# Transformer layer: two feed-forward blocks around an mLSTM and S5 mixer

A Trainium2 kernel in Tile, and a series of changes to it. Each change is traced through the code, then its result is given.

The kernel runs a feed-forward block, a mixer and a second feed-forward block over 256 tokens of width 2048. Every large matmul works on operands split into a rounded F32R part and a remainder. `weights` keeps a short queue of fetched weight chunks, each loaded on the SP queue, rounded on ScalarE and subtracted on VectorE. The mixer computes an mLSTM, whose heads are normalised and gated by `oth`, and an S5 scan over eight groups `j`, whose parts are queued in `self.bg`. PSUM is divided between the `acc` pool with four banks and the `tp` pool with four banks. Hooks set by `after` place smaller pieces of work between the weight steps, and Tile derives the waits from the tiles that each instruction touches.

## The inputs

The reference program's inputs, by name, type and shape:

~~~text
x: float32 [1, 256, 2048]
ffn1_norm: float32 [1, 2048]
ffn1_w1: float32 [1, 2048, 5632]
ffn1_w3: float32 [1, 2048, 5632]
ffn1_w2: float32 [1, 5632, 2048]
mix_norm: float32 [1, 2048]
w_in: float32 [1, 2048, 4104]
conv_w: float32 [1, 4, 1024]
conv_b: float32 [1, 1024]
b_i: float32 [1, 4]
b_f: float32 [1, 4]
mlstm_norm: float32 [1, 1024]
lam_re: float32 [1, 64, 64]
lam_im: float32 [1, 64, 64]
log_dt: float32 [1, 64]
b_re: float32 [1, 64, 64, 16]
b_im: float32 [1, 64, 64, 16]
c_re: float32 [1, 64, 16, 64]
c_im: float32 [1, 64, 16, 64]
d_skip: float32 [1, 64, 16]
w_glu: float32 [1, 1024, 1024]
b_glu: float32 [1, 1024]
w_out: float32 [1, 2048, 2048]
ffn2_norm: float32 [1, 2048]
ffn2_w1: float32 [1, 2048, 5632]
ffn2_w3: float32 [1, 2048, 5632]
ffn2_w2: float32 [1, 5632, 2048]
final_norm: float32 [2048]
~~~

## The kernel

This version passes the check below. Parts that the changes do not touch are left out, as marked.

~~~python
from contextlib import ExitStack
import concourse.bass as bass
import concourse.tile as tile
from concourse import mybir
from concourse._compat import with_exitstack
from concourse.masks import make_identity
F32 = mybir.dt.float32
F32R = mybir.dt.float32r
AF = mybir.ActivationFunctionType
ALU = mybir.AluOpType
AX = mybir.AxisListType
PSUM = bass.MemoryType.PSUM
DRAM = bass.MemoryType.DRAM
P = 128
S = 256
TT = S // P
D = 2048
DFF = 5632
KD = D // P
NC = 512
KK = 2
FCH = DFF // NC
HALVES = (6, 5)
H = 4
DV = 256
L = 64
NCK = S // L
QK0, V0, O0, U0 = 0, 1024, 2048, 3080
GATE0 = 3072
GW = 36
NPAIR = 32
NJ = 8
HC = S // 2
EPS = 1e-6
S5_RATE = 0.69
AHEAD = 2
WIDE = 1088
WARM = 8
MORE_WARM = 4
MAGIC = 12582912.0
LOG2E = 1.4426950408889634
LN2_HI, LN2_LO = 0.693359375, -2.12194440054690583e-4
INV2PI = 0.15915494309189535
TWO_PI = 6.283185307179586476925286766559
def _two_pi_parts():
    import math
    parts, rest = [], TWO_PI
    for bits in (8, 8, 8):
        e = math.floor(math.log2(abs(rest)))
        step = 2.0 ** (e - bits + 1)
        part = math.trunc(rest / step) * step
        parts.append(part)
        rest -= part
    parts.append(rest + 2.4492935982947064e-16)
    return parts
class _Layer:
    def __init__(self, ctx, tc, a, out):
        self.ctx, self.tc, self.nc, self.a, self.out = ctx, tc, tc.nc, a, out
        self.hooks = []
        self.bg = []
        self.rate = 1
        self.credit = 0
        self.steps = self.plan()
        self.ahead = []
    def pool(self, name, bufs=1, space=None, ctx=None):
        kw = {"space": space} if space is not None else {}
        if space is None:
            kw["reuse_waits"] = "tile"
        return (ctx or self.ctx).enter_context(self.tc.tile_pool(name=name, bufs=bufs, **kw))
    def after(self, steps, fn):
        self.hooks.append([steps, fn])
    def tick(self):
# ... lines 73 to 84 left out
    def drain_bg(self):
        while self.bg:
            self.bg.pop(0)()
    def bank(self):
        return self.tp.tile([P, 512], F32, name="tpb")
    def pair(self):
        return [self.acc.tile([P, 512], F32, name="accb") for _ in range(TT)]
    def plan(self):
        steps = []
        def add(name, ks, c0, n=NC):
            steps.extend((name, k, KK, c0, n) for k in ks[::KK])
        def ffn(l):
            c0 = 0
            for n in HALVES:
                for c in range(c0, c0 + n):
                    add(f"ffn{l}_w1", range(KD), c * NC)
                    add(f"ffn{l}_w3", range(KD), c * NC)
                for o in range(3 if l == 2 and c0 else 4):
                    add(f"ffn{l}_w2", range(4 * c0, 4 * (c0 + n)), o * NC)
                c0 += n
# ... lines 105 to 122 left out
        return steps
    def weights(self, name, k, kk, c0, n):
        while self.steps and len(self.ahead) <= AHEAD:
            step = self.steps.pop(0)
            self.ahead.append((step, self.fetch(*step)))
        step, w = self.ahead.pop(0)
        assert step == (name, k, kk, c0, n), (step, name, k, kk, c0, n)
        return w
    def fetch(self, name, k, kk, c0, n):
        nc = self.nc
        view = self.wview(name)
        raw = self.wraw.tile([P, KK * NC], F32, name="wraw")[:, :kk * n]
        nc.sync.dma_start(out=raw.rearrange("p (k n) -> p k n", n=n), in_=view[:, k:k + kk, c0:c0 + n])
        hi = self.whi.tile([P, KK * NC], F32R, name="whi")[:, :kk * n]
        nc.scalar.copy(hi, raw)
        lo = self.wlo.tile([P, KK * NC], F32R, name="wlo")[:, :kk * n]
        nc.vector.tensor_sub(lo, raw, hi.bitcast(F32))
        return hi.rearrange("p (k n) -> p k n", n=n), lo.rearrange("p (k n) -> p k n", n=n)
    def step_tok(self, acc, xs, part, w, n, first, last):
# ... lines 142 to 152 left out
        for t, x, wt in todo:
            left.pop(0)
            nc.tensor.matmul(acc[t][:, :n], lhsT=x, rhs=wt, start=first and t not in seen,
                             stop=last and t not in left)
            seen.add(t)
    def gemm_tok(self, acc, xs, view, ks, c0, n, first=True, last=True):
        for i in range(0, len(ks), KK):
            part = ks[i:i + KK]
            w = self.weights(view, part[0][1], len(part), c0, n)
            self.step_tok(acc, xs, part, w, n, first and i == 0, last and i + KK >= len(ks))
            self.tick()
    def start(self, acc, view, gain):
        W = lambda i: self.weights(view, i * KK, KK, 0, NC)
        M = lambda i, w: self.step_tok(acc, self.xs, [(i * KK, 0), (i * KK + 1, 0)], w, NC, i == 0, i == 7)
        T = lambda c, halves=(0, 1): self.transpose_x(c, gain, halves)
        ET = mybir.EngineType
        with self.tc.manual_schedule(engines={ET.PE, ET.Activation, ET.DVE}):
            self.load_x(0)
            T(0, (0,))
            self.ahead.append((self.steps[0], self.fetch(*self.steps.pop(0))))
            T(0, (1,))
            self.warm(MORE_WARM)
            self.ahead.append((self.steps[0], self.fetch(*self.steps.pop(0))))
            self.load_x(1)
            for i in range(8):
                M(i, W(i))
                if i % 2 == 0 and i < 6:
                    T(i // 2 + 1)
                if i % 2 == 0 and i < 4:
                    self.load_x(i // 2 + 2)
                if i >= 4:
                    self.sumsq(i - 4)
        self.finish_rstd()
    def gemm_ch(self, acc, xs, view, nk, c0):
        nc = self.nc
        for k0 in range(0, nk, KK):
            wh, wl = self.weights(view, k0, KK, c0, NC)
            kw = dict(skip_group_check=True)
            o = lambda nt: acc[nt // 2][:, (nt % 2) * S:(nt % 2 + 1) * S]
            ns = lambda nt: slice(nt * P, (nt + 1) * P)
            for kk in range(KK):
                xh, xl = xs(k0 + kk)
                for nt in range(4):
                    st = k0 + kk == 0 and nt % 2 == 0
                    nc.tensor.matmul(o(nt), lhsT=wh[:, kk, ns(nt)], rhs=xh, start=st, stop=False, **kw)
                    nc.tensor.matmul(o(nt), lhsT=wh[:, kk, ns(nt)], rhs=xl, start=False, stop=False, **kw)
            for kk in range(KK):
                xh, xl = xs(k0 + kk)
                sp = k0 + kk == nk - 1
                for nt in range(4):
                    nc.tensor.matmul(o(nt), lhsT=wl[:, kk, ns(nt)], rhs=xh, start=False, stop=sp, **kw)
            self.tick()
    def wview(self, name):
        return self.a[name][0].rearrange("(k p) n -> p k n", p=P)
    def setup(self):
        nc = self.nc
        self.const = self.pool("const")
        self.xp = self.pool("xp")
        self.xTp = self.pool("xTp")
        self.wraw = self.pool("wrawp", 4)
        self.whi = self.pool("whip", 3)
        self.wlo = self.pool("wlop", 3)
        self.small = self.pool("small", 2)
        self.junkp = self.pool("junkp", 1)
        self.s5p = self.pool("s5p", 2)
        self.dram = self.ctx.enter_context(self.tc.tile_pool(name="s5dram", bufs=1, space=DRAM))
        self.acc = self.ctx.enter_context(self.tc.tile_pool(name="acc", bufs=4, space=PSUM))
        self.tp = self.ctx.enter_context(self.tc.tile_pool(name="tp", bufs=4, space=PSUM))
        c = self.const
        self.x = [self.xp.tile([P, TT, NC], F32, name=f"x{i}") for i in range(4)]
        xin = self.a["x"][0].rearrange("(t p) n -> p t n", p=P)
        vec0 = self.s5p.tile([KD, P], F32, name="vec0", tag="s5k0")
        nc.sync.dma_start(out=vec0, in_=self.a["ffn1_norm"][0].rearrange("(k p) -> k p", p=P))
        self.load_x = lambda i, a=0, b=NC: nc.sync.dma_start(out=self.x[i][:, :, a:b],
                                                             in_=xin[:, :, i * NC + a:i * NC + b])
        idle = self.junkp.tile([P, NC + 112], F32, name="junk")[:, :NC]
# ... lines 229 to 231 left out
        self.ident = c.tile([P, P], F32, name="ident")
        make_identity(nc, self.ident)
        self.ones = c.tile([P, P], F32, name="ones")
        nc.vector.memset(self.ones, 1.0)
        nc.scalar.activation(self.ones[:, 0:1], self.ones[:, 0:1], AF.Square)
        self.mhalf = c.tile([P, 72], F32, name="mhalf")[:, :8]
        nc.vector.memset(self.mhalf, -0.5)
        self.cols0 = c.tile([P, KD], F32, name="cols0")
# ... lines 240 to 243 left out
        vecs = self.s5p.tile([rows, P], F32, name="vecs", tag="s5k0")
# ... lines 245 to 258 left out
        self.cols = c.tile([P, rows], F32, name="cols")
        def late():
            b = self.bank()
            nc.tensor.transpose(b[:, :rows], vecs, self.ident[:rows, :rows])
            nc.vector.tensor_copy(self.cols, b[:, :rows])
            w = where["b_glu"]
            nc.vector.tensor_scalar(self.cols[:, w:w + 8], self.cols[:, w:w + 8], 0.5, None, op0=ALU.mult)
            w = where["mlstm_norm"]
            nc.vector.tensor_scalar(self.cols[:, w:w + 8], self.cols[:, w:w + 8], 0.5, None, op0=ALU.mult)
        self.after(6, late)
        self.col = lambda name, i: self.cols[:, where[name] + i:where[name] + i + 1]
        self.gcol = c.tile([GW, 1], F32, name="gcol")
# ... lines 271 to 273 left out
        self.wgr = c.tile([P, KD, 2 * H], F32, name="wgr")
    def warm(self, n):
        b = self.bank()
        for i in range(n):
            self.tc.keep_in_program_order(self.nc.tensor.matmul(
                b, lhsT=self.idle[:, :P], rhs=self.idle, start=True, stop=True))
    def new_xT(self):
        self.xh = [None] * 4
        self.xl = [None] * 4
        self.ss = self.small.tile([P, TT, 5], F32, name="ss")
    def square(self, dst, src):
        junk = self.junkp.tile([P, NC], F32, name="junk")[:, :src.shape[-1]]
        return self.nc.scalar.activation(junk, src, AF.Square, accum_out=dst)
    def sumsq(self, c):
        for t in range(TT):
            self.square(self.ss[:, t, c:c + 1], self.x[c][:, t, :])
    def transpose_x(self, c, gain, halves=(0, 1)):
        nc = self.nc
        if halves[0] == 0:
            self.xh[c] = self.xTp.tile([P, 4, S], F32R, name=f"xh{c}")
            self.xl[c] = self.xTp.tile([P, 4, S], F32R, name=f"xl{c}")
        xh, xl = self.xh[c], self.xl[c]
        for half in halves:
            b = self.bank()
            for i in range(2):
                kt = half * 2 + i
                for t in range(TT):
                    o = i * S + t * P
                    nc.tensor.transpose(b[:, o:o + P], self.x[c][:, t, kt * P:(kt + 1) * P], self.ident)
            for i in range(2):
                kt = half * 2 + i
                g = gain(c * 4 + kt)
                src = b[:, i * S:(i + 1) * S]
                nc.scalar.activation(xh[:, kt, :], src, AF.Copy, scale=g)
            for i in range(2):
                kt = half * 2 + i
                g = gain(c * 4 + kt)
                src = b[:, i * S:(i + 1) * S]
                nc.vector.scalar_tensor_tensor(xl[:, kt, :], src, g, xh[:, kt, :].bitcast(F32),
                                               op0=ALU.mult, op1=ALU.subtract)
    def xs(self, k):
        return self.xh[k // 4][:, k % 4, :], self.xl[k // 4][:, k % 4, :]
    def finish_rstd(self):
        nc = self.nc
        tot = self.small.tile([P, TT], F32, name="tot")
        nc.vector.tensor_reduce(tot, self.ss[:, :, 0:4], op=ALU.add, axis=AX.X)
        ms = self.small.tile([P, TT], F32, name="ms")
        nc.vector.tensor_scalar(ms, tot, 1.0 / D, EPS, op0=ALU.mult, op1=ALU.add)
        rstd = self.small.tile([P, TT], F32, name="rstd")
        nc.gpsimd.tensor_tensor(rstd, ms, self.mhalf[:, :TT], op=ALU.pow)
        self.rstd = rstd
    def ffn(self, l, chunk_done):
        nc = self.nc
        w1, w3, w2 = (f"ffn{l}_{n}" for n in ("w1", "w3", "w2"))
        with ExitStack() as ctx:
# ... lines 329 to 332 left out
            for hi_, n in enumerate(HALVES):
                gs = []
                self.rate = self.ffn1_rate if l == 1 else 1
                for c in range(n):
# ... lines 337 to 344 left out
                    for t in range(TT):
                        s.append(fp.tile([P, NC], F32, name=f"s{t}"))
# ... lines 347 to 352 left out
                    gh = gp.tile([P, 4, S], F32R, name="gh")
                    gl = gp.tile([P, 4, S], F32R, name="gl")
# ... lines 355 to 370 left out
    def tail(self, w2, gs, c0):
        nc = self.nc
        V = nc.vector
# ... lines 374 to 376 left out
        for half in range(2):
            col = c * NC + half * W
            ws = []
            for i, k0 in enumerate(range(0, n, 4)):
                raw = self.wraw.tile([P, KK * NC], F32, name="wraw")
                nc.sync.dma_start(out=raw.rearrange("p (k n) -> p k n", n=W),
                                  in_=self.wview(w2)[:, c0 * 4 + k0:c0 * 4 + k0 + 4, col:col + W])
                if half and i < 4:
                    hi = self.xTp.tile([P, 4, S], F32R, name=f"xh{i}").rearrange("p k n -> p (k n)")
                    lo = self.xTp.tile([P, 4, S], F32R, name=f"xl{i}").rearrange("p k n -> p (k n)")
                else:
                    hi = self.whi.tile([P, KK * NC], F32R, name="whi")
                    lo = self.wlo.tile([P, KK * NC], F32R, name="wlo")
# ... lines 390 to 403 left out
        for t in range(TT):
# ... lines 405 to 409 left out
            tot = self.small.tile([P, 1], F32, name=f"ftot{t}")
            V.tensor_reduce(tot, self.ss[:, t, :], op=ALU.add, axis=AX.X)
            V.tensor_scalar(tot, tot, 1.0 / D, EPS, op0=ALU.mult, op1=ALU.add)
            r = self.small.tile([P, 1], F32, name=f"frstd{t}")
# ... lines 414 to 449 left out
    def ffn_ctx(self, l, ctx):
        if l == 1:
            self.s5_params(ctx)
        else:
            nc = self.nc
            fn = self.pool("fnp", ctx=ctx).tile([P, D], F32, name="fn")
            nc.scalar.dma_start(out=fn, in_=self.a["final_norm"].partition_broadcast(P))
            self.fn = fn
    def s5_params(self, ctx):
# ... lines 459 to 461 left out
        V, G = nc.vector, nc.gpsimd
        n = [0]
        def T(w=NPAIR, dt=F32):
            n[0] += 1
            return sp.tile([P, w], dt, name=f"sp{n[0]}")
        lamrow = sp.tile([NPAIR, 2, P], F32, name="lamrow")
        ldrow = sp.tile([1, 64], F32, name="ldrow")
        braw = [sp.tile([P, NPAIR, 16], F32, name=f"braw{i}") for i in range(2)]
        craw = [sp.tile([P, NJ, 64], F32, name=f"craw{i}") for i in range(2)]
        tasks = self.bg
        def load(**kw):
            tasks.append(lambda: nc.gpsimd.dma_start(**kw))
# ... lines 474 to 486 left out
        maskh = sp.tile([P, 2], F32, name="maskh")
        maskg = sp.tile([P, 2], F32, name="maskg")
        maskq = sp.tile([P, 4], F32, name="maskq")
# ... lines 490 to 523 left out
        def f_dt():
            exp_parts(ld, em1, s1, s2)
            V.scalar_tensor_tensor(dt_, em1, 1.0, s1.bitcast(F32), op0=ALU.add, op1=ALU.mult)
            V.tensor_tensor(dt_, dt_, s2.bitcast(F32), op=ALU.mult)
        tasks.append(f_dt)
        s1b, s2b, em1b = T(dt=I32), T(dt=I32), T()
        def f_ea():
            V.tensor_tensor(ar, lr, dt_, op=ALU.mult)
            exp_parts(ar, em1b, s1b, s2b)
            V.tensor_tensor(sc, s1b.bitcast(F32), s2b.bitcast(F32), op=ALU.mult)
            V.scalar_tensor_tensor(ea, em1b, 1.0, s1b.bitcast(F32), op0=ALU.add, op1=ALU.mult)
            V.tensor_tensor(ea, ea, s2b.bitcast(F32), op=ALU.mult)
            V.tensor_tensor(eam1, em1b, sc, op=ALU.mult)
            V.scalar_tensor_tensor(eam1, sc, -1.0, eam1, op0=ALU.add, op1=ALU.add)
        tasks.append(f_ea)
        NA = 8 * NPAIR
# ... lines 540 to 542 left out
        def f_ang():
            V.tensor_tensor(av[:, 0, :], li, dt_, op=ALU.mult)
            for m in range(1, 8):
                V.tensor_scalar(av[:, m, :], av[:, 0, :], float(2 ** m), None, op0=ALU.mult)
            V.tensor_scalar(nn, ang, INV2PI, MAGIC, op0=ALU.mult, op1=ALU.add)
            V.tensor_scalar(nn, nn, MAGIC, None, op0=ALU.subtract)
            for part in _two_pi_parts():
                V.scalar_tensor_tensor(ang, nn, -part, ang, op0=ALU.mult, op1=ALU.add)
            V.tensor_scalar(ang, ang, 0.5, None, op0=ALU.mult)
            V.tensor_tensor(h2, ang, ang, op=ALU.mult)
        tasks.append(f_ang)
        def f_sin():
            cs, f = [], 1.0
            for i in range(1, 7):
                f *= -(2 * i) * (2 * i + 1)
                cs.append(1.0 / f)
            cs = cs[::-1]
            V.tensor_scalar(sh, h2, cs[0], None, op0=ALU.mult)
            for cf in cs[1:]:
                V.scalar_tensor_tensor(sh, sh, cf, h2, op0=ALU.add, op1=ALU.mult)
            V.scalar_tensor_tensor(sh, sh, 1.0, ang, op0=ALU.add, op1=ALU.mult)
# ... lines 564 to 582 left out
        self.R = self.const.tile([P, NPAIR], F32, name="R")
# ... lines 584 to 602 left out
        bb = [[sp.tile([P, NPAIR, 16], F32, name=f"bb{ta}{ri}") for ri in range(2)] for ta in range(2)]
        tb = sp.tile([P, NPAIR, 16], F32, name="tb")
        def cmul(dst, x, yr, yi):
            yr_, yi_ = (y.unsqueeze(2).broadcast_to([P, NPAIR, 16]) for y in (yr, yi))
            V.tensor_tensor(dst[0], x[0], yr_, op=ALU.mult)
            V.tensor_tensor(tb, x[1], yi_, op=ALU.mult)
            V.tensor_tensor(dst[0], dst[0], tb, op=ALU.subtract)
            V.tensor_tensor(dst[1], x[0], yi_, op=ALU.mult)
            V.tensor_tensor(tb, x[1], yr_, op=ALU.mult)
            V.tensor_tensor(dst[1], dst[1], tb, op=ALU.add)
        tasks.append(lambda: cmul(bb[1], braw, fr, fi))
        tasks.append(lambda: cmul(bb[0], bb[1], lbr, lbi))
        self.spill = [[self.dram.tile([P, w], F32, name=f"spill{nm}{j}") for nm, w in
                       (("rot", 1024), ("w1", 512), ("w2", 512), ("k0", 128))] for j in range(NJ)]
        def per_j(j):
# ... lines 618 to 620 left out
            tr = [st.tile([P, 4, 64], F32, name=f"tr{i}") for i in range(2)]
# ... lines 622 to 632 left out
            stg = [st.tile([P, 4, 2, 2, 16], F32, name=f"stg{ri}") for ri in range(2)]
            def stage_b():
                mh = maskh.unsqueeze(1).unsqueeze(3).broadcast_to([P, 4, 2, 16])
                for ri in range(2):
                    for ta in range(2):
                        src = bb[ta][ri][:, ii, :].unsqueeze(2).broadcast_to([P, 4, 2, 16])
                        V.tensor_tensor(stg[ri][:, :, ta], src, mh, op=ALU.mult)
            stc = [st.tile([P, 2, 64], F32, name=f"stc{ri}") for ri in range(2)]
            def stage_c():
                for ri in range(2):
                    src = craw[ri][:, j, :].unsqueeze(1).broadcast_to([P, 2, 64])
                    self.tc.keep_in_program_order(V.tensor_tensor(
                        stc[ri], src, maskg.unsqueeze(2).broadcast_to([P, 2, 64]), op=ALU.mult))
# ... lines 646 to 658 left out
            tw = [st.tile([P, 4, 32], F32, name=f"tw{i}") for i in range(2)]
            def clam():
                w = w2.rearrange("p (a q r) -> p a q r", a=4, q=4)
                lr_, li_ = (v[:, ii].unsqueeze(2).broadcast_to([P, 4, 32]) for v in (lbr, lbi))
                V.tensor_tensor(tw[0], w[:, 0], lr_, op=ALU.mult)
                V.tensor_tensor(tw[1], w[:, 1], li_, op=ALU.mult)
                V.tensor_tensor(w[:, 2], tw[0], tw[1], op=ALU.add)
                V.tensor_tensor(tw[0], w[:, 1], lr_, op=ALU.mult)
                V.tensor_tensor(tw[1], w[:, 0], li_, op=ALU.mult)
                V.tensor_tensor(w[:, 3], tw[0], tw[1], op=ALU.subtract)
            def kzero():
# ... lines 670 to 676 left out
                V.tensor_tensor(k0.rearrange("p (q r) -> p q r", q=4),
                                b[:, 0:32].unsqueeze(1).broadcast_to([P, 4, 32]),
                                maskq.unsqueeze(2).broadcast_to([P, 4, 32]), op=ALU.mult)
            def spill():
                for t, d in zip((rot, w1, w2, k0), self.spill[j]):
                    nc.gpsimd.dma_start(out=d, in_=t)
# ... lines 683 to 688 left out
    def s5_tiles(self, skip=None):
        return [self.s5p.tile([P, w], F32, name=f"s5{nm}") if i != skip else None for i, (nm, w) in
                enumerate((("rot", 1024), ("w1", 512), ("w2", 512), ("k0", 128)))]
    def mixer(self, chunk_done):
        nc = self.nc
        V, G, A = nc.vector, nc.gpsimd, nc.scalar
        self.drain_bg()
        self.rate = 1
        with ExitStack() as ctx:
            ma = self.pool("mixa", ctx=ctx)
            mp = self.pool("mix", ctx=ctx)
            tp2 = self.pool("mix2", 2, ctx=ctx)
            win, wglu, wout = "w_in", "w_glu", "w_out"
            ks = [(k, k) for k in range(KD)]
            rstd = lambda t: self.rstd[:, t:t + 1]
            rB = mp.tile([P, S], F32, name="rB")
            hrstd = mp.tile([P, TT], F32, name="hrstd")
            def make_rB():
                b = self.bank()
                for t in range(TT):
                    dg = tp2.tile([P, S], F32, name="dg", tag="th")[:, :P]
                    V.tensor_scalar(dg, self.ident, rstd(t), None, op0=ALU.mult)
                    nc.tensor.matmul(b[:, t * P:(t + 1) * P], lhsT=self.ones, rhs=dg, start=True, stop=True)
                V.tensor_copy(rB, b[:, :S])
                V.tensor_scalar(hrstd, self.rstd, 0.5, None, op0=ALU.mult)
            self.after(7, make_rB)
            uT = [ma.tile([P, 4, 2, HC], F32, name=f"uT{i}", tag=f"uT{i}") for i in range(2)]
            u4 = [ma.tile([P, 8, HC], F32, name=f"u4{i}", tag=f"u4{i}") for i in range(2)]
            def evac_u(hf, acc):
                for b in range(2):
                    V.tensor_tensor(uT[hf][:, 2 * b:2 * b + 2].rearrange("p j t c -> p j c t"),
                                    acc[b].rearrange("p (j c t) -> p j c t", j=2, t=2),
                                    rB.rearrange("p (c t) -> p c t", t=2).unsqueeze(1).broadcast_to([P, 2, HC, 2]),
                                    op=ALU.mult)
                v4 = u4[hf].rearrange("p (j e) c -> p j e c", e=2)
                for q in range(4):
                    for ta in range(2):
                        r = (q % 2) * 64 + ta * 32
                        nc.gpsimd.dma_start(out=v4[r:r + 32, :, q // 2, :],
                                            in_=uT[hf][q * 32:(q + 1) * 32, :, ta, :])
            yT = ma.tile([P, NJ, S], F32, name="yT")
            yh = ma.tile([P, NJ, S], F32R, name="yh")
            yl = ma.tile([P, NJ, S], F32R, name="yl")
            Ss = [mp.tile([P, 4, HC + 1], F32, name=f"S{i}") for i in range(2)]
            for i in range(2):
                G.memset(Ss[i][:, :, 0:1], 0.0)
            Rt = [mp.tile([P, 4, HC], F32, name=f"Rt{i}") for i in range(2)]
            for i in range(2):
                G.memset(Rt[i][:, :, 0:1], 0.0)
            w1x = [mp.tile([P, 4, 2, P], F32, name=f"w1x{i}") for i in range(2)]
            for i in range(2):
                G.memset(w1x[i], 0.0)
            def s5(j):
                hf, jj = j // 4, j % 4
                env = {}
                def load():
                    rot, _, w2, k0 = self.s5_tiles(1)
                    for t, d in zip((rot, w2, k0), (self.spill[j][0],) + tuple(self.spill[j][2:])):
                        nc.sync.dma_start(out=t, in_=d)
                    w1 = w1x[j % 2]
                    for d in range(2):
                        nc.sync.dma_start(out=w1[d * 64:(d + 1) * 64, :, d, :], in_=self.spill[j][1]
                                          [d * 64:(d + 1) * 64, :].rearrange("p (r c) -> p r c", c=P))
                    rv = rot.rearrange("p (a q c) -> p a q c", a=2, q=4)
                    At = [mp.tile([P, 4, HC], F32, name=f"A{i}") for i in range(4)]
                    self.tc.keep_in_program_order(A.copy(
                        Rt[j % 2][:, :, 1:], self.R[:, 4 * j:4 * j + 4].unsqueeze(2).broadcast_to([P, 4, HC - 1])))
                    env["t"] = rv, w1, w2, k0, At
                def drive():
                    rv, w1, w2, k0, At = env["t"]
                    X = []
                    for ri in range(2):
                        b = self.bank()
                        for q in range(4):
                            nc.tensor.matmul(b[:, q * P:(q + 1) * P], lhsT=w1[:, ri * 2 + q // 2, q % 2, :],
                                             rhs=u4[hf][:, 2 * jj + q // 2, :], start=True, stop=True)
                        X.append(b.rearrange("p (q c) -> p q c", q=4))
                    cs, sn = rv[:, 0], rv[:, 1]
                    V.tensor_tensor(At[0], X[0], cs, op=ALU.mult)
                    V.tensor_tensor(At[3], X[0], sn, op=ALU.mult)
                    V.tensor_tensor(At[1], X[1], sn, op=ALU.mult)
                    V.tensor_tensor(At[2], X[1], cs, op=ALU.mult)
                    G.tensor_tensor(At[0], At[0], At[1], op=ALU.add)
                    G.tensor_tensor(At[2], At[2], At[3], op=ALU.subtract)
                def scan():
                    rv, w1, w2, k0, At = env["t"]
                    for a in (0, 2):
                        x = At[a].rearrange("p q c -> p (q c)")
                        V.tensor_tensor_scan(x, Rt[j % 2].rearrange("p q c -> p (q c)"), x, 0.0,
                                             op0=ALU.mult, op1=ALU.add)
                def unrotate():
                    rv, w1, w2, k0, At = env["t"]
                    cs, sn = rv[:, 0], rv[:, 1]
                    zr, zi, Bt = At[0], At[2], (At[1], At[3])
                    G.tensor_tensor(Bt[0], zr, cs, op=ALU.mult)
                    G.tensor_tensor(Bt[1], zi, sn, op=ALU.mult)
                    G.tensor_tensor(Ss[0][:, :, 1:], Bt[0], Bt[1], op=ALU.subtract)
                    G.tensor_tensor(Bt[0], zi, cs, op=ALU.mult)
                    G.tensor_tensor(Bt[1], zr, sn, op=ALU.mult)
                    G.tensor_tensor(Ss[1][:, :, 1:], Bt[0], Bt[1], op=ALU.add)
                def emit():
                    rv, w1, w2, k0, At = env["t"]
                    b = self.bank()
                    kw = dict(skip_group_check=True)
                    nc.tensor.matmul(b[:, 0:HC], lhsT=k0, rhs=uT[hf][:, jj, 0, :], start=True, stop=False, **kw)
                    for ta in range(2):
                        for ri in range(2):
                            for q in range(4):
                                qs = slice(q * 32, (q + 1) * 32)
                                o = ((1 - ta) * 2 + ri) * P + q * 32
                                nc.tensor.matmul(b[qs, ta * HC:(ta + 1) * HC], lhsT=w2[:, o:o + 32],
# ... lines 800 to 803 left out
                def act():
                    A.activation(yT[:, j, :], yT[:, j, :], AF.Gelu_apprx_tanh)
                    A.copy(yh[:, j, :], yT[:, j, :])
                    V.tensor_sub(yl[:, j, :], yT[:, j, :], yh[:, j, :].bitcast(F32))
                return [load, drive, scan, unrotate, emit, act]
            s5_parts = [s5(j) for j in range(NJ)]
            for j in range(NJ + 1):
                now = s5_parts[j] if j < NJ else []
                old = s5_parts[j - 1] if j else []
                self.bg.extend(now[:3] + old[4:5] + now[3:4] + old[5:])
            def u_chunk(hf):
                acc = self.pair()
                self.gemm_ch(acc, self.xs, win, KD, U0 + hf * NC)
                evac_u(hf, acc)
            self.rate = 0
            u_chunk(0)
            wg = mp.tile([P, 2, KD, GW], F32R, name="wg", tag="qkc")
# ... lines 821 to 827 left out
            for k in range(KD):
                xh, xl = self.xs(k)
                for i, (w, x) in enumerate(((0, xh), (0, xl), (1, xh))):
                    nc.tensor.matmul(gbank[0:GW, 0:S], lhsT=wg[:, w, k, :], rhs=x, start=(k == 0 and i == 0),
                                     stop=(k == KD - 1 and i == 2))
            Dm = mp.tile([P, H, 384], F32, name="Dm")
            em = mp.tile([P, TT, H], F32, name="em")
            for i, part in zip((1, 8, 12), self.gates(ma, mp, gbank, rB, Dm, em)):
                self.after(i, part)
            self.rate = S5_RATE
            u_chunk(1)
            oth = mp.tile([P, TT, 1024], F32, name="oth")
            for c in range(2):
                acc = self.pair()
                self.gemm_tok(acc, self.xs, win, ks, O0 + c * NC, NC)
                for t in range(TT):
                    dst = oth[:, t, c * NC:(c + 1) * NC]
                    A.activation(dst, acc[t], AF.Tanh, scale=hrstd[:, t:t + 1])
                    G.tensor_scalar(dst, dst, 1.0, None, op0=ALU.add)
            qkc = mp.tile([P, 8, S], F32, name="qkc", tag="qkc")
            qkp = [None] * 2
            def conv(hf, i):
                j = hf * 4 + i
                src = qkp[hf][:, i, :]
                o = qkc[:, j, :]
                V.tensor_scalar(o, src[:, 3:3 + S], self.col("conv_w", 24 + j), self.col("conv_b", j),
                                op0=ALU.mult, op1=ALU.add)
                for w in range(3):
                    V.scalar_tensor_tensor(o, src[:, w:w + S], self.col("conv_w", w * 8 + j), o,
                                           op0=ALU.mult, op1=ALU.add)
                A.activation(o, o, AF.Silu)
            def scores(h):
                b = self.bank()
                q, k = qkc[:, h, :], qkc[:, 4 + h, :]
                nc.tensor.matmul(b[:, 0:S], lhsT=k[:, 0:P], rhs=q, start=True, stop=True)
                nc.tensor.matmul(b[:, S:S + P], lhsT=k[:, P:S], rhs=q[:, P:S], start=True, stop=True)
                V.scalar_tensor_tensor(Dm[:, h, :], b[:, :384], float(P) ** -0.5, Dm[:, h, :],
                                       op0=ALU.mult, op1=ALU.mult)
            for hf in range(2):
                acc = self.pair()
                self.gemm_ch(acc, self.xs, win, KD, QK0 + hf * NC)
                qkp[hf] = ma.tile([P, WIDE], F32, name=f"qkp{hf}", tag=f"qkp{hf}")[:, :4 * (S + 3)].rearrange("p (j s) -> p j s", j=4)
                G.memset(qkp[hf][:, :, 0:3], 0.0)
# ... lines 871 to 877 left out
            def heads(c):
                banks = [[self.bank() for t in range(TT)] for h in range(2)]
                ss = tp2.tile([P, TT, 2], F32, name="hss")
                den = tp2.tile([P, TT, 2], F32, name="den")
                for h in range(2):
                    hh = 2 * c + h
                    for t in range(TT):
                        o = banks[h][t][:, :DV + 1]
                        nc.tensor.matmul(o, lhsT=Dm[:, hh, t * P:(t + 1) * P], rhs=vx[c][:, 0, h, :],
                                         start=True, stop=(t == 0))
                        if t == 1:
                            nc.tensor.matmul(o, lhsT=Dm[:, hh, S:S + P], rhs=vx[c][:, 1, h, :],
                                             start=False, stop=True)
                        junk = self.junkp.tile([P, NC], F32, name="junk")
                        A.activation(junk[:, :DV], o[:, :DV], AF.Square, accum_out=ss[:, t, h:h + 1])
                        V.tensor_copy(den[:, t, h:h + 1], o[:, DV:])
                V.scalar_tensor_tensor(den, den, -1.0, den, op0=ALU.mult, op1=ALU.max)
                V.tensor_tensor(den, den, em[:, :, 2 * c:2 * c + 2], op=ALU.max)
                V.reciprocal(den, den)
                V.tensor_tensor(ss, ss, den, op=ALU.mult)
                V.tensor_tensor(ss, ss, den, op=ALU.mult)
                V.tensor_scalar(ss, ss, 1.0 / DV, EPS, op0=ALU.mult, op1=ALU.add)
                G.tensor_tensor(ss, ss, self.mhalf[:, 0:4].rearrange("p (t h) -> p t h", t=2), op=ALU.pow)
                V.tensor_tensor(den, den, ss, op=ALU.mult)
                hm[0] = oth.rearrange("p t (h d) -> p t h d", h=H)
                for h in range(2):
                    hh = 2 * c + h
                    for t in range(TT):
                        V.scalar_tensor_tensor(hm[0][:, t, hh, :], banks[h][t][:, :DV], den[:, t, h:h + 1],
                                               oth[:, t, hh * DV:(hh + 1) * DV], op0=ALU.mult, op1=ALU.mult)
            def heads_T(c):
                hmh[c] = ma.tile([P, 4, S], F32R, name=f"hmh{c}", tag=f"qkp{c}")
                hml[c] = ma.tile([P, 4, S], F32R, name=f"hml{c}", tag=f"vx{c}")
                for half in range(2):
                    b = self.bank()
                    hh = 2 * c + half
                    for i in range(2):
                        for t in range(TT):
                            o = i * S + t * P
                            nc.tensor.transpose(b[:, o:o + P], hm[0][:, t, hh, i * P:(i + 1) * P], self.ident)
                    for i in range(2):
                        kt = half * 2 + i
                        g = self.col("mlstm_norm", c * 4 + kt)
                        src = b[:, i * S:(i + 1) * S]
                        A.activation(hmh[c][:, kt, :], src, AF.Copy, scale=g)
                        V.scalar_tensor_tensor(hml[c][:, kt, :], src, g, hmh[c][:, kt, :].bitcast(F32),
                                               op0=ALU.mult, op1=ALU.subtract)
            for c in range(2):
                v = ma.tile([P, WIDE], F32, name=f"vx{c}", tag=f"vx{c}")[:, :4 * (DV + 1)].rearrange("p (t h d) -> p t h d", t=TT, h=2)
                G.memset(v[:, :, :, DV:], 1.0)
                vx.append(v)
                acc = self.pair()
                self.gemm_tok(acc, self.xs, win, ks, V0 + c * NC, NC)
                for t in range(TT):
                    A.activation(v[:, t, :, 0:DV], acc[t].rearrange("p (h d) -> p h d", h=2), AF.Copy, scale=rstd(t))
                if c == 0:
                    for h, n in enumerate((1, 2, 5, 6)):
                        self.after(n, lambda h=h: scores(h))
                    self.after(4, lambda: heads(0))
                    self.after(7, lambda: heads_T(0))
                else:
                    self.after(1, lambda: heads(1))
                    self.after(4, lambda: heads_T(1))
            hx = lambda k: (hmh[k // 4][:, k % 4, :], hml[k // 4][:, k % 4, :])
            def add_x(c, acc):
                for t in range(TT):
                    xt = self.x[c][:, t, :]
                    V.tensor_tensor(xt, acc[t], xt, op=ALU.add)
# ... lines 946 to 958 left out
            hsh = [ma.tile([P, 4, S], F32R, name=f"hsh{i}", tag=f"uT{i}") for i in range(2)]
            hsl = [ma.tile([P, 4, S], F32R, name=f"hsl{i}", tag=f"u4{i}") for i in range(2)]
            def evac_glu(hf, acc):
                for i in range(4):
                    j = hf * 4 + i
                    th = tp2.tile([P, S], F32, name="th")
                    A.activation(th, acc[i // 2][:, (i % 2) * S:(i % 2 + 1) * S], AF.Tanh, scale=0.5,
                                 bias=self.col("b_glu", j))
                    hs = tp2.tile([P, S], F32, name="hs")
                    V.scalar_tensor_tensor(hs.rearrange("p (c t) -> p t c", t=2),
                                           th.rearrange("p (t c) -> p t c", t=2), 1.0,
                                           yT[:, j, :].rearrange("p (t c) -> p t c", t=2), op0=ALU.add, op1=ALU.mult)
                    A.activation(hsh[hf][:, i, :], hs, AF.Copy, scale=0.5)
                    V.scalar_tensor_tensor(hsl[hf][:, i, :], hs, 0.5, hsh[hf][:, i, :].bitcast(F32),
                                           op0=ALU.mult, op1=ALU.subtract)
            for hf in range(2):
                acc = self.pair()
                self.gemm_ch(acc, lambda k: (yh[:, k, :], yl[:, k, :]), wglu, NJ, hf * NC)
                evac_glu(hf, acc)
            sx = lambda k: (hsh[k // 4][:, k % 4, :], hsl[k // 4][:, k % 4, :])
            for c in range(4):
# ... lines 980 to 983 left out
    def gates(self, ma, mp, gbank, rB, Dm, em):
        nc = self.nc
        V, G, A = nc.vector, nc.gpsimd, nc.scalar
        raw = ma.tile([GW, 4, S], F32, name="g_rows", tag="vx1")
        rows = raw[0:H]
        more = ma.tile([H, 4, S], F32, name="g_more", tag="qkp1")
        E = ma.tile([H, NCK, S], F32, name="g_E", tag="vx0")
# ... lines 991 to 995 left out
        zero = mp.tile([H, L], F32, name="g_zero")
        mp_ = mp.tile([H, NCK + 1], F32, name="g_mp")
        ec = mp.tile([P, 8, H], F32, name="g_ec")
        def rows_part():
# ... lines 1000 to 1023 left out
            V.tensor_tensor(mr, bc, M, op=ALU.add)
            V.tensor_scalar(oneh, self.ident[0:H, 0:H].unsqueeze(2).broadcast_to([H, H, P]), -1.0, None, op0=ALU.mult)
        def columns_part():
            b = self.bank()
            src = [E[:, c, 0:P] for c in range(NCK)] + [E[:, c, P:S] for c in (2, 3)] + [mr[:, 0:P], mr[:, P:S]]
            for i, s in enumerate(src):
                nc.tensor.transpose(b[:, i * H:(i + 1) * H], s, self.ident[0:H, 0:H])
            V.tensor_copy(ec, b[:, 0:8 * H].rearrange("p (i h) -> p i h", h=H))
            A.activation(em, ec[:, 6:8, :], AF.Exp, scale=-1.0)
        def matrix_part():
            for h2 in range(2):
                b = self.bank()
                for hh in range(2):
                    nc.tensor.matmul(b[:, hh * S:(hh + 1) * S], lhsT=oneh[:, h2 * 2 + hh, :], rhs=M,
                                     start=True, stop=True)
                for hh in range(2):
                    h = h2 * 2 + hh
                    mb = b[:, hh * S:(hh + 1) * S]
                    for o, c0, n in ((0, 0, NCK), (S, NCK, NCK // 2)):
                        t0 = S - n * L
                        V.tensor_tensor(Dm[:, h, o:o + n * L].rearrange("p (c t) -> p c t", c=n),
                                        mb[:, t0:].rearrange("p (c t) -> p c t", c=n),
                                        ec[:, c0:c0 + n, h:h + 1].broadcast_to([P, n, L]), op=ALU.add)
                    V.tensor_scalar(Dm[:, h, :], Dm[:, h, :], 0.0, None, op0=ALU.min)
                    A.activation(Dm[:, h, :], Dm[:, h, :], AF.Exp)
            for o in (0, S):
                v = Dm[:, :, o:o + P]
                G.affine_select(out=v, in_=v, pattern=[[0, H], [1, P]], compare_op=ALU.is_ge, fill=0.0,
                                base=0, channel_multiplier=-1)
# ... lines 1053 to 1057 left out
        def then(gain):
            def done(c):
                if c == 0:
                    self.new_xT()
                self.sumsq(c)
                if c == 3:
                    self.finish_rstd()
                    self.after(2, lambda: self.transpose_x(c, gain))
                else:
                    self.after(1, lambda: self.transpose_x(c, gain))
            return done
# ... lines 1069 to 1071 left out
        def done(c):
            if c == 0:
                self.new_xT()
            self.sumsq(c)
            for t in range(TT):
                nc.gpsimd.tensor_tensor(self.x[c][:, t, :], self.x[c][:, t, :], self.fn[:, c * NC:(c + 1) * NC],
                                        op=ALU.mult)
        self.ffn(2, done)
@with_exitstack
def layer_kernel(ctx: ExitStack, tc: tile.TileContext, a: dict, out: bass.AP):
    ET = mybir.EngineType
    with tc.manual_schedule(engines={ET.SP}):
        _Layer(ctx, tc, a, out).run()
_INS = ["x", "ffn1_norm", "ffn1_w1", "ffn1_w3", "ffn1_w2", "mix_norm", "w_in", "conv_w", "conv_b", "b_i", "b_f",
        "mlstm_norm", "lam_re", "lam_im", "log_dt", "b_re", "b_im", "c_re", "c_im", "d_skip", "w_glu", "b_glu",
        "w_out", "ffn2_norm", "ffn2_w1", "ffn2_w3", "ffn2_w2", "final_norm"]
_OUT = (1, S, D)
def kernel(**inputs):
# ... lines 1090 to 1096 left out
    for name in _INS:
        v = _np.ascontiguousarray(inputs[name])
        arrays[f"in_{name}_dram"] = v
        args[name] = nc.dram_tensor(f"in_{name}_dram", v.shape, _mybir.dt.from_np(v.dtype), kind="ExternalInput").ap()
    out = nc.dram_tensor("out_0_dram", _OUT, F32, kind="ExternalOutput").ap()
# ... lines 1102 to 1106 left out
~~~

## The check

Each version is built for the chip and then run in the instruction-level simulator with its race detector on. The run must end, and the outputs must be finite and agree with the reference within bounds. A version can fail by a data race (a PSUM bank conflict among them), a semaphore race, a deadlock, NaN or inf, wrong values, a read of memory that it has not written, or a refusal by the build. The simulator fills memory that was never written with NaN and refuses most reads of bytes that still belong to an earlier tile. Tile gives a tile its slot at its first write; tiles of one tag take their slots in the order in which the code first writes them, while other ready work may be reordered; a deadlock over slots is found when the kernel is built.

## Change 1, to the kernel above

~~~diff
--- before.py
+++ after.py
@@ -843,7 +843,6 @@
                 for t in range(TT):
                     dst = oth[:, t, c * NC:(c + 1) * NC]
                     A.activation(dst, acc[t], AF.Tanh, scale=hrstd[:, t:t + 1])
-                    G.tensor_scalar(dst, dst, 1.0, None, op0=ALU.add)
             qkc = mp.tile([P, 8, S], F32, name="qkc", tag="qkc")
             qkp = [None] * 2
             def conv(hf, i):
@@ -891,6 +890,8 @@
                         junk = self.junkp.tile([P, NC], F32, name="junk")
                         A.activation(junk[:, :DV], o[:, :DV], AF.Square, accum_out=ss[:, t, h:h + 1])
                         V.tensor_copy(den[:, t, h:h + 1], o[:, DV:])
+                        oh = oth[:, t, hh * DV:(hh + 1) * DV]
+                        V.scalar_tensor_tensor(oh, oh, 1.0, o[:, :DV], op0=ALU.add, op1=ALU.mult)
                 V.scalar_tensor_tensor(den, den, -1.0, den, op0=ALU.mult, op1=ALU.max)
                 V.tensor_tensor(den, den, em[:, :, 2 * c:2 * c + 2], op=ALU.max)
                 V.reciprocal(den, den)
~~~

The change removes the GpSimd addition of 1.0 to oth and adds, inside the matmul loop of heads, a Vector operation that adds 1.0 to oth and multiplies it by o. Two things are to be checked: whether the value written to hm[0] contains the factor banks[h][t] exactly once, and whether each oth element receives 1.0 exactly once before heads_T reads it.

Inside the matmul loop `o` is `banks[h][t][:, :DV + 1]`, and the added operation stores (`oth` + 1.0) · `o[:, :DV]` back into `oth[:, t, hh * DV:(hh + 1) * DV]`. After that loop the final operation still stands: `V.scalar_tensor_tensor(hm[0][:, t, hh, :], banks[h][t][:, :DV], den[:, t, h:h + 1],` with `oth` as its last operand and `op0=ALU.mult, op1=ALU.mult`. Tile orders it behind the added write, because both touch the same `oth` bytes. It computes o · den · ((1 + tanh) · o). The numerator enters twice, so each head output is the gate times `den` times the square of the numerator. The sign of the numerator is lost as well.

For the 1.0, `A.activation(dst, acc[t], AF.Tanh, scale=hrstd[:, t:t + 1])` leaves the bare tanh, and the GpSimd line is gone. `heads(0)` covers `hh` 0 and 1 and `heads(1)` covers 2 and 3, for both `t`, so each element gets 1.0 once. That place holds, but `heads_T` transposes squared numerators and the output is wrong.

Verdict: it gives wrong values.

Result: the version gave wrong values.

~~~text
output 0 (1, 256, 2048): relative error 1.411e+00 (under 2e-2 is asked for); farthest at (0, 94, 466): 65.39562225341797 for -89.8919448852539
~~~

## Change 2, to the kernel above

~~~diff
--- before.py
+++ after.py
@@ -742,44 +742,40 @@
                 hf, jj = j // 4, j % 4
                 env = {}
                 def load():
-                    rot, _, w2, k0 = self.s5_tiles(1)
-                    for t, d in zip((rot, w2, k0), (self.spill[j][0],) + tuple(self.spill[j][2:])):
+                    rot, w1, w2, k0 = self.s5_tiles()
+                    for t, d in zip((rot, w1, w2, k0), self.spill[j]):
                         nc.sync.dma_start(out=t, in_=d)
-                    w1 = w1x[j % 2]
-                    for d in range(2):
-                        nc.sync.dma_start(out=w1[d * 64:(d + 1) * 64, :, d, :], in_=self.spill[j][1]
-                                          [d * 64:(d + 1) * 64, :].rearrange("p (r c) -> p r c", c=P))
                     rv = rot.rearrange("p (a q c) -> p a q c", a=2, q=4)
-                    At = [mp.tile([P, 4, HC], F32, name=f"A{i}") for i in range(4)]
+                    At = [mp.tile([P, 2, 4, HC], F32, name=f"A{i}") for i in range(2)]
                     self.tc.keep_in_program_order(A.copy(
                         Rt[j % 2][:, :, 1:], self.R[:, 4 * j:4 * j + 4].unsqueeze(2).broadcast_to([P, 4, HC - 1])))
                     env["t"] = rv, w1, w2, k0, At
                 def drive():
                     rv, w1, w2, k0, At = env["t"]
-                    X = []
-                    for ri in range(2):
-                        b = self.bank()
-                        for q in range(4):
-                            nc.tensor.matmul(b[:, q * P:(q + 1) * P], lhsT=w1[:, ri * 2 + q // 2, q % 2, :],
-                                             rhs=u4[hf][:, 2 * jj + q // 2, :], start=True, stop=True)
-                        X.append(b.rearrange("p (q c) -> p q c", q=4))
-                    cs, sn = rv[:, 0], rv[:, 1]
-                    V.tensor_tensor(At[0], X[0], cs, op=ALU.mult)
-                    V.tensor_tensor(At[3], X[0], sn, op=ALU.mult)
-                    V.tensor_tensor(At[1], X[1], sn, op=ALU.mult)
-                    V.tensor_tensor(At[2], X[1], cs, op=ALU.mult)
-                    G.tensor_tensor(At[0], At[0], At[1], op=ALU.add)
-                    G.tensor_tensor(At[2], At[2], At[3], op=ALU.subtract)
+                    bs = [self.bank() for d in range(2)]
+                    for b4 in range(4):
+                        for d in range(2):
+                            ds = slice(d * 64, (d + 1) * 64)
+                            nc.tensor.matmul(bs[d][:, b4 * P:(b4 + 1) * P], lhsT=w1[ds, b4 * P:(b4 + 1) * P],
+                                             rhs=u4[hf][ds, 2 * jj + b4 % 2, :], start=True, stop=True,
+                                             tile_position=(d * 64, 0))
+                    for d in range(2):
+                        for ri in range(2):
+                            x = bs[d][:, ri * S:(ri + 1) * S].rearrange("p (q c) -> p q c", q=2)
+                            V.tensor_tensor(At[ri][:, :, d::2, :], x.unsqueeze(1).broadcast_to([P, 2, 2, HC]),
+                                            rv[:, :, d::2, :], op=ALU.mult)
+                    G.tensor_tensor(At[0][:, 0], At[0][:, 0], At[1][:, 1], op=ALU.add)
+                    G.tensor_tensor(At[1][:, 0], At[1][:, 0], At[0][:, 1], op=ALU.subtract)
                 def scan():
                     rv, w1, w2, k0, At = env["t"]
-                    for a in (0, 2):
-                        x = At[a].rearrange("p q c -> p (q c)")
+                    for a in range(2):
+                        x = At[a][:, 0].rearrange("p q c -> p (q c)")
                         V.tensor_tensor_scan(x, Rt[j % 2].rearrange("p q c -> p (q c)"), x, 0.0,
                                              op0=ALU.mult, op1=ALU.add)
                 def unrotate():
                     rv, w1, w2, k0, At = env["t"]
                     cs, sn = rv[:, 0], rv[:, 1]
-                    zr, zi, Bt = At[0], At[2], (At[1], At[3])
+                    zr, zi, Bt = At[0][:, 0], At[1][:, 0], (At[1][:, 1], At[0][:, 1])
                     G.tensor_tensor(Bt[0], zr, cs, op=ALU.mult)
                     G.tensor_tensor(Bt[1], zi, sn, op=ALU.mult)
                     G.tensor_tensor(Ss[0][:, :, 1:], Bt[0], Bt[1], op=ALU.subtract)
~~~

The change loads w1 compactly, runs the drive matmuls as two 64-row tiles into one bank each, and keeps the four rotation products in two larger At tiles. Two things are to be checked: whether each w1 and u4 slice reaches the bs[d] columns that its At slice expects, and whether scan and unrotate read the At halves that hold the former At[0] to At[3].

Formerly block `q` of bank `ri` held `w1` column block `ri * 2 + q // 2`, nonzero only on the 64 rows of half `q % 2`, times `u4` row `2 * jj + q // 2`. Now bank `bs[d]`, block `b4`, holds column block `b4` on rows `ds`, times row `2 * jj + b4 % 2`. With `b4` = 2 · ri + q // 2 and `d` = q % 2 these are equal products without the zero rows. The slice `ri * S:(ri + 1) * S` covers `b4` = 2ri and 2ri + 1, which are `q` = d and d + 2, exactly `d::2`. Row tile 0 writes only `bs[0]` and row tile 64 only `bs[1]`, so the rule in the Trainium skill's "PSUM — Partial Sum Buffer" against two row tiles on one bank is kept.

In `rv` index 0 is the cosine and 1 the sine. So `At[0][:, 0]`, `At[1][:, 1]`, `At[1][:, 0]` and `At[0][:, 1]` are the former `At[0]` to `At[3]`. The sum, the difference and the scan use halves 0 of both tiles, the former 0 and 2. In `unrotate`, `zr`, `zi` and `Bt` name the former 0, 2 and (1, 3).

Verdict: it passes the check.

Result: the version passed the check.

## Change 3, to the kernel above

~~~diff
--- before.py
+++ after.py
@@ -891,6 +891,8 @@
                         junk = self.junkp.tile([P, NC], F32, name="junk")
                         A.activation(junk[:, :DV], o[:, :DV], AF.Square, accum_out=ss[:, t, h:h + 1])
                         V.tensor_copy(den[:, t, h:h + 1], o[:, DV:])
+                        oh = oth[:, t, hh * DV:(hh + 1) * DV]
+                        V.scalar_tensor_tensor(oh, oh, 1.0, o[:, :DV], op0=ALU.add, op1=ALU.mult)
                 V.scalar_tensor_tensor(den, den, -1.0, den, op0=ALU.mult, op1=ALU.max)
                 V.tensor_tensor(den, den, em[:, :, 2 * c:2 * c + 2], op=ALU.max)
                 V.reciprocal(den, den)
@@ -903,8 +905,7 @@
                 for h in range(2):
                     hh = 2 * c + h
                     for t in range(TT):
-                        V.scalar_tensor_tensor(hm[0][:, t, hh, :], banks[h][t][:, :DV], den[:, t, h:h + 1],
-                                               oth[:, t, hh * DV:(hh + 1) * DV], op0=ALU.mult, op1=ALU.mult)
+                        A.activation(hm[0][:, t, hh, :], hm[0][:, t, hh, :], AF.Copy, scale=den[:, t, h:h + 1])
             def heads_T(c):
                 hmh[c] = ma.tile([P, 4, S], F32R, name=f"hmh{c}", tag=f"qkp{c}")
                 hml[c] = ma.tile([P, 4, S], F32R, name=f"hml{c}", tag=f"vx{c}")
~~~

The change multiplies oth by o inside the matmul loop of heads, with an addition of 1.0, and replaces the final Vector product by a ScalarE scaling of hm[0] by den. Two things are to be checked: whether hm[0], as a view of oth, holds the finished product when the scaling reads it, and whether each oth element receives 1.0 exactly once after the Tanh.

`hm[0] = oth.rearrange("p t (h d) -> p t h d", h=H)` copies nothing, so `hm[0][:, t, hh, :]` and `oth[:, t, hh * DV:(hh + 1) * DV]` are the same 256 elements. The added Vector operation overwrites them in place with a product by `o[:, :DV]`, once per `t` and `hh`. The ScalarE scaling by `den[:, t, h:h + 1]` reads those bytes later in program order, and Tile makes it wait for the write. The numerator and `den` each enter once, so the first place holds.

For the 1.0, the O chunks run `A.activation(dst, acc[t], AF.Tanh, scale=hrstd[:, t:t + 1])` and then `G.tensor_scalar(dst, dst, 1.0, None, op0=ALU.add)`. The diff leaves that line in place, so `oth` already holds 1 + tanh when `heads` begins. The added operation has `op0=ALU.add` with scalar 1.0 and makes it 2 + tanh before multiplying. With the 0.5 folded into the `mlstm_norm` columns, the gate becomes 0.5 · (2 + tanh) in place of 0.5 · (1 + tanh). Every head output is off by half of its normalised numerator, before the norm weight.

Verdict: it gives wrong values.

Result: the version gave wrong values.

~~~text
output 0 (1, 256, 2048): relative error 4.475e-01 (under 2e-2 is asked for); farthest at (0, 86, 491): 54.18861770629883 for 3.9286000728607178
~~~
